# A change to a kernel

A Trainium2 kernel in Tile for eight cores. Each change is traced through the code before it is run; then its result is given, and at the end why.

## The inputs

From the reference program:

~~~python
D_MODEL = 1024
BATCH = 1
SEQ = 1024
DEPTH = 1
HEAD_DIM = D_MODEL // 16
CONV_HEADS = 6
POOL_GROUPS = 4
SGU_HEADS = 6
CONV_W = CONV_HEADS * HEAD_DIM
POOL_W = POOL_GROUPS * HEAD_DIM
SGU_W = SGU_HEADS * HEAD_DIM
D_MIX = CONV_W + POOL_W + SGU_W
D_IN = 3 * CONV_W + POOL_W + 2 * SGU_W
CONV_K = 3
POOL_WINDOWS = (2, 4, 8, 16)
CHUNK = 128
N_EXPERTS = 32
N_GROUPS = 4
EXPERTS_PER_GROUP = N_EXPERTS // N_GROUPS
TOP_K = 2
D_FF = D_MODEL // 2
ROW_BLOCK = 128
ADA_CHUNKS = 6
DEEPNORM_ALPHA = (2 * DEPTH) ** 0.25
DEEPNORM_BETA = (8 * DEPTH) ** -0.25
LN_EPS = 1e-5
kernel_name = "hybrid_conv_pool_sgu_grouped_moe_deepnorm"
_drawn_inputs = setup_float32
def setup_float32(seed: int = 0) -> dict:
    key = jax.random.key(0)
    ks = jax.random.split(key, 24)
    f32 = jnp.float32
    nrm = lambda k, shape, sc: jax.random.normal(k, shape, f32) * sc
    L, D = DEPTH, D_MODEL
    return {
        "x": nrm(ks[0], (BATCH, SEQ, D), 1.0),
        "c": nrm(ks[1], (BATCH, D), 1.0),
        "w_ada": nrm(ks[2], (L, D, ADA_CHUNKS * D), 0.5 * D ** -0.5),
        "b_ada": nrm(ks[3], (L, ADA_CHUNKS * D), 0.01),
        "w_in": nrm(ks[4], (L, D, D_IN), D ** -0.5),
        "conv_w": nrm(ks[5], (L, CONV_K, CONV_W), CONV_K ** -0.5),
        "conv_b": nrm(ks[6], (L, CONV_W), 0.01),
        "pool_w": nrm(ks[7], (L, POOL_GROUPS, HEAD_DIM, HEAD_DIM), HEAD_DIM ** -0.5),
        "pool_scale": 1.0 + nrm(ks[8], (L, POOL_W), 0.1),
        "sgu_ln_g": 1.0 + nrm(ks[9], (L, SGU_W), 0.01),
        "sgu_ln_b": nrm(ks[10], (L, SGU_W), 0.01),
        "sgu_w": nrm(ks[11], (L, SGU_HEADS, CHUNK, CHUNK), CHUNK ** -0.5),
        "sgu_b": 1.0 + nrm(ks[12], (L, SGU_HEADS, CHUNK), 0.01),
        "w_out": nrm(ks[13], (L, D_MIX, D), DEEPNORM_BETA * D_MIX ** -0.5),
        "ln1_g": 1.0 + nrm(ks[14], (L, D), 0.01),
        "ln1_b": nrm(ks[15], (L, D), 0.01),
        "w_router": nrm(ks[16], (D, N_EXPERTS), D ** -0.5),
        "b_router": nrm(ks[17], (N_EXPERTS,), 0.01),
        "w_gate": nrm(ks[18], (L, N_EXPERTS, D, D_FF), D ** -0.5),
        "w_up": nrm(ks[19], (L, N_EXPERTS, D, D_FF), D ** -0.5),
        "w_down": nrm(ks[20], (L, N_EXPERTS, D_FF, D), DEEPNORM_BETA * D_FF ** -0.5),
        "ln2_g": 1.0 + nrm(ks[21], (L, D), 0.01),
        "ln2_b": nrm(ks[22], (L, D), 0.01),
    }
def setup_float32(seed=0):
    import zlib
    import numpy as np
    out = dict(_drawn_inputs(seed))
    spreads = {}
    factors = {'b_ada': 3.76,
     'conv_b': 23.793,
     'pool_scale': 6.601,
     'sgu_ln_g': 23.529,
     'sgu_ln_b': 37.513,
     'sgu_b': 25.058,
     'ln1_g': 4.267,
     'ln1_b': 4.443,
     'b_router': 5.821,
     'ln2_g': 170.983,
     'ln2_b': 172.814}
    for name, (base, spread) in spreads.items():
        noise = np.random.default_rng([zlib.crc32(name.encode()), seed]).standard_normal(out[name].shape)
        drawn = base * np.exp(spread * noise) if base else spread * noise
        out[name] = __import__('jax').numpy.asarray(drawn.astype(out[name].dtype))
    for name, factor in factors.items():
        out[name] = (out[name] * factor).astype(out[name].dtype)
    return out
def setup_inputs():
    return {k: jnp.asarray(v).astype(jnp.bfloat16) for k, v in setup_float32(0).items()}
~~~

## The kernel

This version passes the check below. Parts that the changes do not touch are left out, as marked.

~~~python
import numpy as np
import concourse.bass as bass
from concourse import mybir
BF = mybir.dt.bfloat16
F32 = mybir.dt.float32
U32 = mybir.dt.uint32
I32 = mybir.dt.int32
ALU = mybir.AluOpType
ACTF = mybir.ActivationFunctionType
ALPHA = 2.0 ** 0.25
EPS = 1e-5
ALL = [list(range(8))]
def input_shard_spec():
    c = ("core_a", "core_b", "hbm")
    return {
        "w_ada": (None, None, c),
        "b_ada": (None, c),
        "w_gate": (None, c, None, None),
        "w_up": (None, c, None, None),
        "w_down": (None, c, None, None),
    }
def kernel(tc, ins, outs):
    nc = tc.nc
    out = outs[0]
    V, S, G, PE, SP = nc.vector, nc.scalar, nc.gpsimd, nc.tensor, nc.sync
# ... lines 26 to 40 left out
    tab_d = nc.inline_tensor(tab_np, name="tab_c")
    cnt_d = nc.inline_tensor(cnt_np, name="cnt_c")
    rcw_d = nc.inline_tensor(rcw_np, name="rcw_c")
    hd = nc.dram_tensor("hd", [1024, 1024], BF)
    yd = [nc.dram_tensor(f"yd{h}", [1152, 512], BF) for h in range(2)]
    pid = nc.partition_id()
    SYNC = mybir.DependencyInfo(mybir.DependencyClass.Sync, mybir.DependencyReason.DATA)
    X = mybir.AxisListType.X
    with tc.sbuf_pool(name="wp", bufs=1) as wp, tc.sbuf_pool(name="cp", bufs=1) as cp:
        wall = wp.tile([128, 4, 12288], BF, name="wall")
        wflat = wall[:].rearrange("p e f -> p (e f)")
        ji = cp.tile([128, 128], I32, name="ji")
        jf = cp.tile([128, 128], F32, name="jf")
        idf = cp.tile([128, 128], F32, name="idf")
        idb = cp.tile([128, 128], BF, name="idb")
        tri = cp.tile([128, 128], BF, name="tri")
        trige = cp.tile([128, 128], BF, name="trige")
        onesb = cp.tile([128, 128], BF, name="onesb")
        onesf = cp.tile([128, 128], F32, name="onesf")
        iota1 = cp.tile([128, 128], BF, name="iota1")
        pcol = cp.tile([128, 1], F32, name="pcol")
        tab = cp.tile([128, 8], F32, name="tab")
        cnt = cp.tile([128, 2, 16], F32, name="cnt")
        rcw = cp.tile([128, 2], F32, name="rcw")
        pka = cp.tile([16, 128], BF, name="pka")
        pk = cp.tile([32, 128], BF, name="pk")
        pkaT = cp.tile([128, 16], F32, name="pkaT")
        pkT = cp.tile([128, 32], F32, name="pkT")
        xa = cp.tile([128, 1024], BF, name="xa")
        ada_all = cp.tile([128, 8, 6], F32, name="ada_all")
        adac = ada_all[:].rearrange("p a b -> p (a b)")
        A2 = cp.tile([128, 8], F32, name="A2")
        B2 = cp.tile([128, 8], F32, name="B2")
        wrp = cp.tile([128, 8, 32], F32, name="wrp")
        rbias = cp.tile([1, 32], F32, name="rbias")
        meta = cp.tile([128, 4], F32, name="meta")
        metaA = cp.tile([128, 8, 4], F32, name="metaA")
        lrow = [cp.tile([128, 1024], BF, name=f"lrow{i}") for i in range(4)]
        l1g, l1b, l2g, l2b = lrow
        g2bc = cp.tile([128, 1024], F32, name="g2bc")
        dmy = cp.tile([1, 8], F32, name="dmy")
        mp_cm = tc.sbuf_pool(name="mp", bufs=1)
        mp = mp_cm.__enter__()
        xhl = mp.tile([16, 1024], BF, name="xhl")
        wa = wall[:, 2, 0:6144].rearrange("p (k f) -> p k f", k=8)
        winA = wall[:, 3, 0:9216].rearrange("p (k f) -> p k f", k=8)
        winB = mp.tile([128, 8, 1024], BF, name="winB")
        wout = mp.tile([128, 8, 1024], BF, name="wout")
        wsn = mp.tile([128, 6, 128], BF, name="wsn")
        wsT = mp.tile([128, 6, 128], BF, name="wsT")
        pw = mp.tile([128, 2, 128], BF, name="pw")
        sgb = mp.tile([1, 6, 128], BF, name="sgb")
        sg_g = mp.tile([128, 384], BF, name="sg_g")
        sg_b = mp.tile([128, 384], BF, name="sg_b")
        wrf = mp.tile([128, 8, 32], BF, name="wrf")
        brr = mp.tile([1, 32], BF, name="brr")
        lnr = wall[0:1, 1, 0:4096].rearrange("p (i f) -> p i f", i=4)
        wl = []
        def load(o, i, lag=3):
            d = SP.dma_start(out=o, in_=i)
            if len(wl) >= lag:
                tc.add_manual_dep(d.ins, wl[-lag].ins.name, SYNC, reason="load throttle")
            wl.append(d)
        SP.dma_start(out=pka[0:8, :], in_=ins["c"][0].rearrange("(r q) -> r q", q=128))
        SP.dma_start(out=pka[8:14, :], in_=ins["b_ada"][0].rearrange("(r q) -> r q", q=128))
# ... lines 106 to 108 left out
        xf = ins["x"][0]
        S.dma_start(out=xa[:], in_=xf[bass.ds(pid * 128, 128), :])
        S.dma_start(out=xhl[:], in_=xf[bass.ds((pid * 128 + 1008) % 1024, 16), :])
        for i, nm in enumerate(("ln1_g", "ln1_b", "ln2_g", "ln2_b")):
            S.dma_start(out=lnr[:, i], in_=ins[nm][0:1])
        S.dma_start(out=pk[0:8, :], in_=ins["ln1_g"][0].rearrange("(r q) -> r q", q=128))
        S.dma_start(out=pk[8:16, :], in_=ins["ln1_b"][0].rearrange("(r q) -> r q", q=128))
        S.dma_start(out=pk[16:25, :], in_=ins["conv_w"][0].rearrange("k (r q) -> (k r) q", q=128))
        S.dma_start(out=pk[25:28, :], in_=ins["conv_b"][0].rearrange("(r q) -> r q", q=128))
        S.dma_start(out=pk[28:30, :], in_=ins["pool_scale"][0].rearrange("(r q) -> r q", q=128))
        C_L1G, C_L1B, C_CW, C_CB, C_PS = 0, 8, 16, 25, 28
        S.dma_start(out=tab[:], in_=tab_d[bass.ds(pid, 1), :].to_broadcast([128, 8]))
        S.dma_start(out=cnt[:].rearrange("p a b -> p (a b)"), in_=cnt_d[bass.ds(pid, 1)].rearrange("o p f -> (o p) f"))
        S.dma_start(out=rcw[:], in_=rcw_d[:, :])
        S.dma_start(out=wsn[:], in_=ins["sgu_w"][0].rearrange("h t s -> (h t) s").rearrange("(p j) s -> p j s", j=6))
        V.memset(pw[:], 0.0)
        for g in range(4):
            h = g % 2
            S.dma_start(out=pw[64 * h:64 * h + 64, g // 2, 64 * h:64 * h + 64], in_=ins["pool_w"][0, g])
        S.dma_start(out=sgb[:], in_=ins["sgu_b"][0:1])
        S.dma_start(out=sg_g[:], in_=ins["sgu_ln_g"][0:1].to_broadcast([128, 384]))
        S.dma_start(out=sg_b[:], in_=ins["sgu_ln_b"][0:1].to_broadcast([128, 384]))
        S.dma_start(out=wrf[:], in_=ins["w_router"].rearrange("(k p) f -> p k f", p=128))
        S.dma_start(out=brr[:], in_=ins["b_router"].rearrange("(o f) -> o f", o=1))
        w_in = ins["w_in"][0].rearrange("(k p) f -> p k f", p=128)
        load(winB[:, :, 640:1024], w_in[:, :, 1792:2176])
        load(winB[:, :, 0:256], w_in[:, :, 1152:1408])
        load(winB[:, :, 256:640], w_in[:, :, 1408:1792])
        load(winA[:, :, 384:768], w_in[:, :, 384:768])
        load(winA[:, :, 768:1152], w_in[:, :, 768:1152])
        load(winA[:, :, 0:384], w_in[:, :, 0:384])
        w_o = ins["w_out"][0].rearrange("(k p) f -> p k f", p=128)
        for hf in range(2):
# ... lines 142 to 153 left out
        ii = cp.tile([128, 128], I32, name="ii")
        G.iota(ii[:], pattern=[[1, 128]], base=1, channel_multiplier=0)
        V.tensor_copy(iota1[:], ii[:])
        pi = cp.tile([128, 1], I32, name="pi")
        G.iota(pi[:], pattern=[[0, 1]], base=0, channel_multiplier=1)
        V.tensor_copy(pcol[:], pi[:])
        ndump = cp.tile([128, 1], F32, name="ndump")
        mhalf = cp.tile([128, 1], F32, name="mhalf")
        V.memset(mhalf[:], -0.5)
        dumpc = cp.tile([128, 1], F32, name="dumpc")
        i4 = cp.tile([128, 4], F32, name="i4")
# ... lines 165 to 167 left out
        with tc.psum_pool(name="pmix", bufs=1) as ps:
            def pt(shape, dt, nm):
                return ps.tile(shape, dt, name=nm, tag="t", bufs=2)
# ... lines 171 to 173 left out
            csil = mp.tile([128, 8], F32, name="csil")
            c2 = mp.tile([128, 8, 2], BF, name="c2")
# ... lines 176 to 179 left out
            xT = mp.tile([128, 8, 144], BF, name="xT", tag="dg")
# ... lines 181 to 187 left out
            adps = ps.tile([128, 6, 2], F32, name="adps", tag="a")
# ... lines 189 to 191 left out
            ada_o = mp.tile([128, 6], F32, name="ada_o")
            ada_t = mp.tile([128, 6], F32, name="ada_t")
# ... lines 194 to 212 left out
            sc1 = mp.tile([128, 8], F32, name="sc1")
            hf32 = mp.tile([128, 8, 144], F32, name="hf32", tag="bigA")
            hT = mp.tile([128, 8, 144], BF, name="hT")
            hL = mp.tile([128, 8, 144], BF, name="hL")
# ... lines 217 to 225 left out
            def wcol(col, n, k):
                return winA[:, k, col:col + n] if col < 1152 else winB[:, k, col - 1152:col - 1152 + n]
            def zblk(dst, col, n0, n, lo):
                for k in range(8):
                    PE.matmul(dst, wcol(col, 128, k), hT[:, k, n0:n0 + n], start=(k == 0), stop=(k == 7 and not lo))
                    if lo:
                        PE.matmul(dst, wcol(col, 128, k), hL[:, k, n0:n0 + n], start=False, stop=(k == 7))
            vps = ps.tile([128, 384], F32, name="vps", tag="z", bufs=3)
# ... lines 234 to 236 left out
            vst = mp.tile([128, 6], F32, name="vst")
            vag = mp.tile([128, 2], F32, name="vag")
            vrs = mp.tile([128, 1], F32, name="vrs")
            vn = mp.tile([128, 384], F32, name="vn", tag="vn")
            vb = mp.tile([128, 384], BF, name="vb")
            vbl = mp.tile([128, 384], BF, name="vbl")
# ... lines 243 to 251 left out
            pps = ps.tile([128, 2, 144], F32, name="pps", tag="z", bufs=3)
            for b in range(2):
                zblk(pps[:, b], 1152 + 128 * b, 0, 144, True)
            pz = mp.tile([128, 2, 144], F32, name="pz")
            S.copy(pz[:], pps[:])
            G.tensor_scalar(pz[:, :, 0:16], pz[:, :, 0:16], tab[:, 0:1], None, ALU.mult)
            s2 = mp.tile([128, 2, 144], F32, name="s2")
            s4 = mp.tile([128, 2, 144], F32, name="s4")
            s8 = mp.tile([128, 144], F32, name="s8")
            s16 = mp.tile([128, 144], F32, name="s16")
# ... lines 262 to 265 left out
            plf = mp.tile([128, 2, 128], F32, name="plf")
# ... lines 267 to 271 left out
            plb = mp.tile([128, 2, 128], BF, name="plb")
            plbl = mp.tile([128, 2, 128], BF, name="plbl")
# ... lines 274 to 276 left out
            yT = mp.tile([128, 8, 128], BF, name="yT")
            yL = mp.tile([128, 5, 128], BF, name="yL")
            ups = ps.tile([128, 3, 128], F32, name="ups", tag="z", bufs=3)
            for b in range(3):
                zblk(ups[:, b], 1408 + 128 * b, 16, 128, True)
            us = mp.tile([128, 3, 128], F32, name="us", tag="gcs")
            ys = mp.tile([128, 3, 128], F32, name="ys")
            S.copy(us[:], ups[:])
            for hh in range(2):
                mps = ps.tile([128, 3, 128], F32, name="mps", tag="m")
# ... lines 287 to 295 left out
            gcps = ps.tile([128, 3, 144], F32, name="gcps", tag="z", bufs=3)
            for b in range(3):
                zblk(gcps[:, b], 384 + 128 * b, 0, 144, False)
            gcs = mp.tile([128, 3, 144], F32, name="gcs", tag="gcs")
            S.copy(gcs[:], gcps[:])
            xcps = ps.tile([128, 3, 144], F32, name="xcps", tag="z", bufs=3)
            for b in range(3):
                zblk(xcps[:, b], 768 + 128 * b, 0, 144, False)
            tt = mp.tile([128, 3, 144], F32, name="tt")
            V.tensor_mul(tt[:], gcs[:], xcps[:])
            V.tensor_scalar(tt[:, :, 0:16], tt[:, :, 0:16], tab[:, 0:1], None, ALU.mult)
            cv = mp.tile([128, 3, 128], F32, name="cv", tag="vn")
# ... lines 308 to 312 left out
            plps = ps.tile([128, 2, 128], F32, name="plps", tag="m")
# ... lines 314 to 316 left out
            yp = mp.tile([128, 2, 128], F32, name="yp")
# ... lines 318 to 321 left out
            gbps = ps.tile([128, 3, 128], F32, name="gbps", tag="z", bufs=3)
# ... lines 323 to 325 left out
            sc2 = mp.tile([128, 8], F32, name="sc2")
# ... lines 327 to 330 left out
            g1bc = mp.tile([128, 1024], F32, name="g1bc", tag="bigA")
            A2bc = mp.tile([128, 1024], F32, name="A2bc")
            B2bc = mp.tile([128, 1024], F32, name="B2bc")
            for dst, src, base in ((g1bc, adac, 16), (A2bc, A2, 0), (B2bc, B2, 0), (g2bc, adac, 40)):
                for hf in range(2):
                    dg = mp.tile([128, 4, 128], F32, name="dg", tag="dg")
                    for k in range(4):
                        c = base + 4 * hf + k
                        G.tensor_scalar(dg[:, k], idf[:], src[:, c:c + 1], None, ALU.mult)
                    rps = pt([128, 512], F32, "rps")
                    PE.matmul(rps[:], onesf[:], dg[:].rearrange("p a b -> p (a b)"), start=True, stop=True)
                    S.copy(dst[:, 512 * hf:512 * hf + 512], rps[:])
            wr32 = mp.tile([128, 8, 32], F32, name="wr32")
            G.tensor_copy(wr32[:], wrf[:])
            G.tensor_mul(wrp[:], wr32[:], A2[:].unsqueeze(2).to_broadcast([128, 8, 32]))
            rbp = ps.tile([1, 32], F32, name="rbp", tag="a")
# ... lines 347 to 349 left out
            xh = cp.tile([128, 1024], F32, name="xh")
            r1 = mp.tile([128, 1024], F32, name="r1")
            h2b = cp.tile([128, 1024], BF, name="h2b")
            st1 = mp.tile([128, 2, 6], F32, name="st1")
            for hf in range(2):
                ops_ = ps.tile([128, 512], F32, name="ops_", tag="z", bufs=3)
# ... lines 356 to 363 left out
            ag1 = mp.tile([128, 2], F32, name="ag1")
            rs1 = mp.tile([128, 1], F32, name="rs1")
            nm1 = mp.tile([128, 1], F32, name="nm1")
# ... lines 367 to 377 left out
        for e in range(4):
# ... lines 379 to 387 left out
            if e == 2:
                czero = cp.tile([128, 512], BF, name="czero")
# ... lines 390 to 396 left out
        ep = ep_cm.__enter__()
        with tc.collective(replica_groups=ALL, shared_outs=[hd[:, :]], sems=1, stream="h") as cc:
# ... lines 399 to 401 left out
        x1h = ep.tile([128, 1024], BF, name="x1h")
        x1l = ep.tile([128, 1024], BF, name="x1l")
        x1f = ep.tile([128, 1024], F32, name="x1f", tag="r2")
        with tc.psum_pool(name="prt", bufs=1) as ps:
            xhT = ep.tile([128, 8, 128], F32, name="xhT")
            for hf in range(2):
                tps = ps.tile([128, 4, 128], F32, name="tps2", tag="t", bufs=2)
# ... lines 409 to 412 left out
            lps = ps.tile([128, 32], F32, name="lps", tag="l")
# ... lines 414 to 416 left out
            mx = ep.tile([128, 1], F32, name="mx")
            ee = ep.tile([128, 4, 8], F32, name="ee")
            V.tensor_reduce(mx[:], lps[:], X, ALU.max, negate=True)
            S.activation(ee[:].rearrange("p a b -> p (a b)"), lps[:], ACTF.Exp, bias=mx[:])
            t8 = ep.tile([128, 4, 8], F32, name="t8")
            for g in range(4):
                V.max(t8[:, g], ee[:, g])
            gs = ep.tile([128, 8], F32, name="gs")
            V.memset(gs[:], -1.0)
            V.tensor_add(gs[:, 0:4], t8[:, :, 0], t8[:, :, 1])
            gm = ep.tile([128, 8], F32, name="gm")
            gi = ep.tile([128, 8], U32, name="gi")
            V.max(gm[:], gs[:])
            V.max_index(gi[:], gm[:], gs[:])
            gif = ep.tile([128, 1], F32, name="gif")
            V.tensor_copy(gif[:], gi[:, 0:1])
            gsel = ep.tile([128, 4], F32, name="gsel")
            V.tensor_scalar(gsel[:], i4[:], gif[:], None, ALU.is_equal)
            em = ep.tile([128, 4, 8], F32, name="em")
            V.tensor_mul(em[:], ee[:], gsel[:].unsqueeze(2).to_broadcast([128, 4, 8]))
            em2 = em[:].rearrange("p a b -> p (a b)")
            tm = ep.tile([128, 8], F32, name="tm")
            tix = ep.tile([128, 8], U32, name="tix")
# ... lines 440 to 442 left out
            sm = ep.tile([128, 1], F32, name="sm")
# ... lines 444 to 451 left out
            V.scalar_tensor_tensor(x1f[:], xh[:], ALPHA, l1g[:], ALU.mult, ALU.mult)
            V.scalar_tensor_tensor(x1f[:], l1b[:], ALPHA, x1f[:], ALU.mult, ALU.add)
            S.copy(x1h[:], x1f[:])
            V.tensor_sub(x1l[:], x1f[:], x1h[:])
            eb = tab[:, 1:5].unsqueeze(1).to_broadcast([128, 8, 4])
            a1 = ep.tile([128, 8, 4], F32, name="a1")
            a2 = ep.tile([128, 8, 4], F32, name="a2")
            M = ep.tile([128, 8, 4], F32, name="M")
            Mb = ep.tile([128, 8, 4], BF, name="Mb")
            W = ep.tile([128, 8, 4], F32, name="W")
# ... lines 462 to 466 left out
            rkps = ps.tile([128, 8, 4], F32, name="rkps", tag="l")
# ... lines 468 to 470 left out
            totps = ps.tile([128, 4], F32, name="totps", tag="l2")
# ... lines 472 to 476 left out
            rk = ep.tile([128, 8, 4], F32, name="rk")
            V.scalar_tensor_tensor(rk[:], rkps[:], 1.0, M[:], ALU.add, ALU.mult)
            tot = ep.tile([128, 4], F32, name="tot")
            S.copy(tot[:], totps[:])
        with tc.psum_pool(name="pex", bufs=1) as ps:
            def mkR(n, nm, bufs=1):
                t = ep.tile([128, n, 8, 5], BF, name=nm)
                V.memset(t[:], 1.0)
                V.tensor_copy(t[:, :, :, 0], pcol[:].unsqueeze(1).to_broadcast([128, n, 8]))
                V.tensor_scalar(t[:, :, :, 1], iota1[:, 0:8].unsqueeze(1).to_broadcast([128, n, 8]), -1.0, None, ALU.add)
                return t
            def dispatch(n, rks, Wv, R, sfx):
                whi = ep.tile([128, n, 8], F32, name="whi" + sfx)
                P = ep.tile([128, n, 8, 128], BF, name="P" + sfx)
                ips = ps.tile([128, n, 5], F32, name="ips" + sfx, tag="i")
                isb = ep.tile([128, n, 5], F32, name="isb" + sfx)
                tok = ep.tile([128, n], F32, name="tok" + sfx)
                gix = ep.tile([128, n], U32, name="gix" + sfx)
                six = ep.tile([128, n], U32, name="six" + sfx)
                wt = ep.tile([128, n], F32, name="wt" + sfx)
                V.tensor_copy(R[:, :, :, 3], Wv)
                V.tensor_sub(R[:, :, :, 4], Wv, R[:, :, :, 3])
                for e in range(n):
                    for b in range(8):
                        V.tensor_scalar(P[:, e, b], iota1[:], rks(e)[:, b:b + 1], None, ALU.is_equal)
                    for b in range(8):
                        PE.matmul(ips[:, e], P[:, e, b], R[:, e, b], start=(b == 0), stop=(b == 7))
                V.tensor_copy(isb[:], ips[:])
                V.scalar_tensor_tensor(tok[:], isb[:, :, 1], 128.0, isb[:, :, 0], ALU.mult, ALU.add)
                V.tensor_copy(gix[:], tok[:])
                V.tensor_add(wt[:], isb[:, :, 3], isb[:, :, 4])
                V.scalar_tensor_tensor(tok[:], isb[:, :, 2], ndump[:], tok[:], ALU.mult, ALU.add)
                V.tensor_scalar(six[:], tok[:], dumpc[:], None, ALU.add)
                xgs = []
                for e in range(n):
                    xg = ep.tile([128, 1024], BF, name="xg" + sfx, tag="xg", bufs=5)
                    G.indirect_dma_start(out=xg[:], out_offset=None, in_=hd[:, :],
                                         in_offset=bass.IndirectOffsetOnAxis(ap=gix[:, e:e + 1], axis=0))
                    xgs.append(xg)
                return xgs, wt, six
            def gateup(xg, wslice):
                xps = ps.tile([128, 8, 128], BF, name="xps2", tag="t", bufs=2)
                for k in range(8):
                    PE.transpose(xps[:, k], xg[:, 128 * k:128 * k + 128], idb[:])
                XT = ep.tile([128, 8, 128], BF, name="XT", bufs=2)
                S.copy(XT[:], xps[:])
                aT = ep.tile([128, 4, 128], BF, name="aT", bufs=2)
                for fh in range(2):
                    gu = ps.tile([128, 2, 2, 128], F32, name="gu", tag="g", bufs=3)
                    for m in range(2):
                        for f in range(2):
                            for k in range(8):
                                PE.matmul(gu[:, m, f], wslice(m * 4096 + k * 512 + (2 * fh + f) * 128, 128), XT[:, k], start=(k == 0), stop=(k == 7))
                    sg = ep.tile([128, 2, 128], F32, name="sg", bufs=2)
                    S.activation(sg[:], gu[:, 0], ACTF.Silu)
                    V.tensor_mul(aT[:, 2 * fh:2 * fh + 2], sg[:], gu[:, 1])
                return aT
            def down(aT, wt, six, wslice):
                for hf in range(2):
                    ysb = ep.tile([128, 512], BF, name="ysb", bufs=6)
                    yps = ps.tile([128, 512], F32, name="yps", tag="y", bufs=2)
                    for f in range(4):
                        PE.matmul(yps[:], aT[:, f], wslice(8192 + f * 1024 + 512 * hf, 512), start=(f == 0), stop=(f == 3))
                    V.scalar_tensor_tensor(ysb[:], yps[:], wt, g2bc[:, 512 * hf:512 * hf + 512], ALU.mult, ALU.mult)
                    G.indirect_dma_start(out=yd[hf][:, :], out_offset=bass.IndirectOffsetOnAxis(ap=six, axis=0),
                                         in_=ysb[:], in_offset=None, compute_op=ALU.add)
            R4 = mkR(4, "R4")
            R1 = mkR(1, "R1")
            xgs, wts, sixs = dispatch(4, lambda e: rk[:, :, e], W[:].rearrange("p b e -> p e b"), R4, "s")
            nbe = ep.tile([128, 4], F32, name="nbe")
            cum = ep.tile([128, 5], F32, name="cum")
            V.tensor_scalar(nbe[:], tot[:], 128.0, None, ALU.is_gt)
            for b in range(2, 8):
                V.scalar_tensor_tensor(nbe[:], tot[:], 128.0 * b, nbe[:], ALU.is_gt, ALU.add)
# ... lines 551 to 553 left out
            qv = ep.tile([128, 1], F32, name="qv")
            V.memset(qv[:], 0.0)
            def overflow():
                sA = ep.tile([128, 4], F32, name="sA")
                sB = ep.tile([128, 4], F32, name="sB")
                V.tensor_scalar(sA[:], cum[:, 0:4], qv[:], None, ALU.is_le)
                V.tensor_scalar(sB[:], cum[:, 1:5], qv[:], None, ALU.is_gt)
                V.tensor_mul(sA[:], sA[:], sB[:])
                t8a = ep.tile([128, 8, 4], F32, name="t8a")
                rkq = ep.tile([128, 8], F32, name="rkq")
                Wq = ep.tile([128, 8], F32, name="Wq")
                offq = ep.tile([128, 1], F32, name="offq")
                eq = ep.tile([128, 1], F32, name="eq")
                eqi = ep.tile([128, 1], I32, name="eqi")
                sbc = sA[:].unsqueeze(1).to_broadcast([128, 8, 4])
                V.tensor_mul(t8a[:], rk[:], sbc)
                V.tensor_reduce(rkq[:], t8a[:], X, ALU.add)
                V.tensor_mul(t8a[:], W[:], sbc)
                V.tensor_reduce(Wq[:], t8a[:], X, ALU.add)
                V.tensor_mul(sB[:], sA[:], cum[:, 0:4])
                V.tensor_reduce(offq[:], sB[:], X, ALU.add)
                V.tensor_sub(offq[:], qv[:], offq[:])
                V.tensor_scalar(offq[:], offq[:], 1.0, 128.0, ALU.add, ALU.mult)
                V.tensor_scalar(rkq[:], rkq[:], offq[:], None, ALU.subtract)
                V.tensor_mul(sB[:], sA[:], i4[:])
                V.tensor_reduce(eq[:], sB[:], X, ALU.add)
                V.tensor_scalar(eqi[:], eq[:], 12288.0, None, ALU.mult)
                V.tensor_scalar(qv[:], qv[:], 1.0, None, ALU.add)
                er = PE.value_load(eqi[0:1, 0:1], min_val=0, max_val=3 * 12288)
                return rkq, Wq, er
            rkq, Wq, er0 = overflow()
            xgq, wtq, sixq = dispatch(1, lambda e: rkq[:], Wq[:].unsqueeze(1), R1, "q")
            nov = ep.tile([128, 1], I32, name="nov")
# ... lines 587 to 589 left out
            xall = xgs + xgq
            wf = [wst(0), wst(1), wst(2), wst(3), wdy(er0)]
            wv = [wts[:, e:e + 1] for e in range(4)] + [wtq[:, 0:1]]
            sv = [sixs[:, e:e + 1] for e in range(4)] + [sixq[:, 0:1]]
            prev = None
            for i in range(5):
                aT = gateup(xall[i], wf[i])
                if prev is not None:
                    down(prev, wv[i - 1], sv[i - 1], wf[i - 1])
                prev = aT
            down(prev, wv[4], sv[4], wf[4])
            nloop = nc.values_load(nov[0:1, 0:1], min_val=0, max_val=32)
            with tc.For_i(0, nloop, 1):
                rkl, Wl, erl = overflow()
                xgl, wtl, sixl = dispatch(1, lambda e: rkl[:], Wl[:].unsqueeze(1), R1, "q")
                aTl = gateup(xgl[0], wdy(erl))
                down(aTl, wtl[:, 0:1], sixl[:, 0:1], wdy(erl))
        yall = ep.tile([128, 2, 8, 512], BF, name="yall")
        for hf in range(2):
# ... lines 609 to 612 left out
        with tc.psum_pool(name="pfin", bufs=1) as ps:
            st2 = ep.tile([128, 2, 6], F32, name="st2")
            sps = []
            for hf in range(2):
                sp_ = ps.tile([128, 512], F32, name="sps", bufs=2)
# ... lines 618 to 625 left out
            ag2 = ep.tile([128, 2], F32, name="ag2")
            rs2 = ep.tile([128, 1], F32, name="rs2")
            nm2 = ep.tile([128, 1], F32, name="nm2")
            ob = ep.tile([128, 1024], BF, name="ob")
            r2 = ep.tile([128, 1024], F32, name="r2", tag="r2")
# ... lines 631 to 643 left out
        oall = ep.tile([128, 8, 1024], BF, name="oall")
        with tc.collective(replica_groups=ALL, shared_outs=[oall[:]], sems=1, stream="o") as cc:
            (recv,) = cc.sems
            inc = cc.remote_dma_broadcast_einops(oall[:], ob[:], remote_sem=recv, repeat="R p f -> S p R f")
            cc.wait_inc(recv, inc, acquire=[oall[:]])
        SP.dma_start(out=out[0].rearrange("(r p) f -> p r f", p=128), in_=oall[:])
        ep_cm.__exit__(None, None, None)
~~~

## The check

Each version is built for the chip and then run in the instruction-level simulator with its race detector on. The run must end, and the outputs must be finite and agree with the reference within bounds. A version can fail by a data race, a semaphore race, a deadlock, NaN or inf, wrong values, a read of memory that it has not written, or a refusal by the build. The simulator fills memory that was never written with NaN and refuses most reads of bytes that still belong to an earlier tile. Tile gives a tile its slot at its first write; tiles of one tag take their slots in the order in which the code first writes them, while other ready work may be reordered; a deadlock over slots is found when the kernel is built. The race detector takes semaphore waits and drains, with what follows from them, as order. Queue order serves between TensorE's matmuls and transposes, except in the row-tile case below; on another engine it does not order a compute instruction's write after an earlier compute instruction's read, whatever the distance. It also counts as data races, when nothing orders them, two engines on one PSUM bank and 32-partition quadrant, reads included; two matmuls from different row tiles of one tiling mode into one bank and quadrant; and two Pool instructions in which different Q7 cores both read or both write the same 16 partitions, the cores being counted from each operand's start partition. A wait on an engine's compute instruction covers its earlier compute instructions. Most reads of SBUF or PSUM bytes last written under another tensor's name are refused, padding included.

## Change 1, to the kernel above

~~~diff
--- before.py
+++ after.py
@@ -1,4 +1,5 @@
 import numpy as np
+from concourse.libnrt import PhysicalAddress, get_dma_mask_from_physical, logical_to_physical_core_id
 import concourse.bass as bass
 from concourse import mybir
 BF = mybir.dt.bfloat16
@@ -44,6 +45,7 @@
     hd = nc.dram_tensor("hd", [1024, 1024], BF)
     yd = [nc.dram_tensor(f"yd{h}", [1152, 512], BF) for h in range(2)]
     pid = nc.partition_id()
+    QB = 32
     SYNC = mybir.DependencyInfo(mybir.DependencyClass.Sync, mybir.DependencyReason.DATA)
     X = mybir.AxisListType.X
     with tc.sbuf_pool(name="wp", bufs=1) as wp, tc.sbuf_pool(name="cp", bufs=1) as cp:
@@ -107,36 +109,35 @@
         for a, b in ((0, 3), (3, 6), (6, 8)):
             load(wa[:, a:b], w_ada[:, a:b])
         xf = ins["x"][0]
-        S.dma_start(out=xa[:], in_=xf[bass.ds(pid * 128, 128), :])
-        S.dma_start(out=xhl[:], in_=xf[bass.ds((pid * 128 + 1008) % 1024, 16), :])
+        SP.dma_start(out=xa[:], in_=xf[bass.ds(pid * 128, 128), :])
+        SP.dma_start(out=xhl[:], in_=xf[bass.ds((pid * 128 + 1008) % 1024, 16), :])
         for i, nm in enumerate(("ln1_g", "ln1_b", "ln2_g", "ln2_b")):
-            S.dma_start(out=lnr[:, i], in_=ins[nm][0:1])
-        S.dma_start(out=pk[0:8, :], in_=ins["ln1_g"][0].rearrange("(r q) -> r q", q=128))
-        S.dma_start(out=pk[8:16, :], in_=ins["ln1_b"][0].rearrange("(r q) -> r q", q=128))
-        S.dma_start(out=pk[16:25, :], in_=ins["conv_w"][0].rearrange("k (r q) -> (k r) q", q=128))
-        S.dma_start(out=pk[25:28, :], in_=ins["conv_b"][0].rearrange("(r q) -> r q", q=128))
-        S.dma_start(out=pk[28:30, :], in_=ins["pool_scale"][0].rearrange("(r q) -> r q", q=128))
+            SP.dma_start(out=lnr[:, i], in_=ins[nm][0:1])
+        SP.dma_start(out=pk[0:8, :], in_=ins["ln1_g"][0].rearrange("(r q) -> r q", q=128))
+        SP.dma_start(out=pk[8:16, :], in_=ins["ln1_b"][0].rearrange("(r q) -> r q", q=128))
+        SP.dma_start(out=pk[16:25, :], in_=ins["conv_w"][0].rearrange("k (r q) -> (k r) q", q=128))
+        SP.dma_start(out=pk[25:28, :], in_=ins["conv_b"][0].rearrange("(r q) -> r q", q=128))
+        SP.dma_start(out=pk[28:30, :], in_=ins["pool_scale"][0].rearrange("(r q) -> r q", q=128))
         C_L1G, C_L1B, C_CW, C_CB, C_PS = 0, 8, 16, 25, 28
-        S.dma_start(out=tab[:], in_=tab_d[bass.ds(pid, 1), :].to_broadcast([128, 8]))
-        S.dma_start(out=cnt[:].rearrange("p a b -> p (a b)"), in_=cnt_d[bass.ds(pid, 1)].rearrange("o p f -> (o p) f"))
-        S.dma_start(out=rcw[:], in_=rcw_d[:, :])
-        S.dma_start(out=wsn[:], in_=ins["sgu_w"][0].rearrange("h t s -> (h t) s").rearrange("(p j) s -> p j s", j=6))
+        SP.dma_start(out=tab[:], in_=tab_d[bass.ds(pid, 1), :].to_broadcast([128, 8]))
+        SP.dma_start(out=cnt[:].rearrange("p a b -> p (a b)"), in_=cnt_d[bass.ds(pid, 1)].rearrange("o p f -> (o p) f"))
+        SP.dma_start(out=rcw[:], in_=rcw_d[:, :])
+        SP.dma_start(out=wsn[:], in_=ins["sgu_w"][0].rearrange("h t s -> (h t) s").rearrange("(p j) s -> p j s", j=6))
         V.memset(pw[:], 0.0)
         for g in range(4):
             h = g % 2
-            S.dma_start(out=pw[64 * h:64 * h + 64, g // 2, 64 * h:64 * h + 64], in_=ins["pool_w"][0, g])
-        S.dma_start(out=sgb[:], in_=ins["sgu_b"][0:1])
-        S.dma_start(out=sg_g[:], in_=ins["sgu_ln_g"][0:1].to_broadcast([128, 384]))
-        S.dma_start(out=sg_b[:], in_=ins["sgu_ln_b"][0:1].to_broadcast([128, 384]))
-        S.dma_start(out=wrf[:], in_=ins["w_router"].rearrange("(k p) f -> p k f", p=128))
-        S.dma_start(out=brr[:], in_=ins["b_router"].rearrange("(o f) -> o f", o=1))
+            SP.dma_start(out=pw[64 * h:64 * h + 64, g // 2, 64 * h:64 * h + 64], in_=ins["pool_w"][0, g])
+        SP.dma_start(out=sgb[:], in_=ins["sgu_b"][0:1])
+        SP.dma_start(out=sg_g[:], in_=ins["sgu_ln_g"][0:1].to_broadcast([128, 384]))
+        SP.dma_start(out=sg_b[:], in_=ins["sgu_ln_b"][0:1].to_broadcast([128, 384]))
+        SP.dma_start(out=wrf[:], in_=ins["w_router"].rearrange("(k p) f -> p k f", p=128))
+        SP.dma_start(out=brr[:], in_=ins["b_router"].rearrange("(o f) -> o f", o=1))
         w_in = ins["w_in"][0].rearrange("(k p) f -> p k f", p=128)
-        load(winB[:, :, 640:1024], w_in[:, :, 1792:2176])
-        load(winB[:, :, 0:256], w_in[:, :, 1152:1408])
-        load(winB[:, :, 256:640], w_in[:, :, 1408:1792])
-        load(winA[:, :, 384:768], w_in[:, :, 384:768])
-        load(winA[:, :, 768:1152], w_in[:, :, 768:1152])
-        load(winA[:, :, 0:384], w_in[:, :, 0:384])
+        for c0, n in ((1792, 384), (1152, 256), (1408, 384), (384, 384), (768, 384), (0, 384)):
+            for kh in range(2):
+                ks = slice(4 * kh, 4 * kh + 4)
+                dst = winA[:, ks, c0:c0 + n] if c0 < 1152 else winB[:, ks, c0 - 1152:c0 - 1152 + n]
+                load(dst, w_in[:, ks, c0:c0 + n])
         w_o = ins["w_out"][0].rearrange("(k p) f -> p k f", p=128)
         for hf in range(2):
             for kh in range(2):
@@ -331,14 +332,23 @@
             g1bc = mp.tile([128, 1024], F32, name="g1bc", tag="bigA")
             A2bc = mp.tile([128, 1024], F32, name="A2bc")
             B2bc = mp.tile([128, 1024], F32, name="B2bc")
-            for dst, src, base in ((g1bc, adac, 16), (A2bc, A2, 0), (B2bc, B2, 0), (g2bc, adac, 40)):
+            cols = mp.tile([128, 4, 8], F32, name="cols")
+            G.tensor_copy(cols[:, 0], adac[:, 16:24])
+            G.tensor_copy(cols[:, 1], A2[:])
+            G.tensor_copy(cols[:, 2], B2[:])
+            G.tensor_copy(cols[:, 3], adac[:, 40:48])
+            cps = pt([32, 128], F32, "cps")
+            PE.transpose(cps[:], cols[:].rearrange("p a b -> p (a b)"), idf[:])
+            chl = mp.tile([32, 2, 128], BF, name="chl")
+            V.tensor_copy(chl[:, 0], cps[:])
+            V.tensor_sub(chl[:, 1], cps[:], chl[:, 0])
+            rows = wall[0:2, 1, 4096:8192]
+            for h in range(2):
+                S.dma_start(out=rows[h:h + 1].rearrange("o (r q) -> o r q", q=128), in_=chl[:, h].unsqueeze(0))
+            for i, dst in enumerate((g1bc, A2bc, B2bc, g2bc)):
                 for hf in range(2):
-                    dg = mp.tile([128, 4, 128], F32, name="dg", tag="dg")
-                    for k in range(4):
-                        c = base + 4 * hf + k
-                        G.tensor_scalar(dg[:, k], idf[:], src[:, c:c + 1], None, ALU.mult)
                     rps = pt([128, 512], F32, "rps")
-                    PE.matmul(rps[:], onesf[:], dg[:].rearrange("p a b -> p (a b)"), start=True, stop=True)
+                    PE.matmul(rps[:], onesb[0:2, :], rows[:, 1024 * i + 512 * hf:1024 * i + 512 * hf + 512], start=True, stop=True)
                     S.copy(dst[:, 512 * hf:512 * hf + 512], rps[:])
             wr32 = mp.tile([128, 8, 32], F32, name="wr32")
             G.tensor_copy(wr32[:], wrf[:])
@@ -449,10 +459,6 @@
                 inc = cc.remote_dma_broadcast_einops(metaA[:], meta[:], remote_sem=recv, repeat="R p f -> S p R f")
                 cc.wait_inc(recv, inc, acquire=[metaA[:]])
             S.activation(dmy[:, 3:4], tm[0:1, 0:1], ACTF.Silu)
-            V.scalar_tensor_tensor(x1f[:], xh[:], ALPHA, l1g[:], ALU.mult, ALU.mult)
-            V.scalar_tensor_tensor(x1f[:], l1b[:], ALPHA, x1f[:], ALU.mult, ALU.add)
-            S.copy(x1h[:], x1f[:])
-            V.tensor_sub(x1l[:], x1f[:], x1h[:])
             eb = tab[:, 1:5].unsqueeze(1).to_broadcast([128, 8, 4])
             a1 = ep.tile([128, 8, 4], F32, name="a1")
             a2 = ep.tile([128, 8, 4], F32, name="a2")
@@ -479,75 +485,72 @@
             tot = ep.tile([128, 4], F32, name="tot")
             S.copy(tot[:], totps[:])
         with tc.psum_pool(name="pex", bufs=1) as ps:
-            def mkR(n, nm, bufs=1):
-                t = ep.tile([128, n, 8, 5], BF, name=nm)
+            def mkR(nm):
+                t = ep.tile([128, 8, 5], BF, name=nm)
                 V.memset(t[:], 1.0)
-                V.tensor_copy(t[:, :, :, 0], pcol[:].unsqueeze(1).to_broadcast([128, n, 8]))
-                V.tensor_scalar(t[:, :, :, 1], iota1[:, 0:8].unsqueeze(1).to_broadcast([128, n, 8]), -1.0, None, ALU.add)
+                V.tensor_copy(t[:, :, 0], pcol[:].to_broadcast([128, 8]))
+                V.tensor_scalar(t[:, :, 1], iota1[:, 0:8], -1.0, None, ALU.add)
                 return t
-            def dispatch(n, rks, Wv, R, sfx):
-                whi = ep.tile([128, n, 8], F32, name="whi" + sfx)
-                P = ep.tile([128, n, 8, 128], BF, name="P" + sfx)
-                ips = ps.tile([128, n, 5], F32, name="ips" + sfx, tag="i")
-                isb = ep.tile([128, n, 5], F32, name="isb" + sfx)
-                tok = ep.tile([128, n], F32, name="tok" + sfx)
-                gix = ep.tile([128, n], U32, name="gix" + sfx)
-                six = ep.tile([128, n], U32, name="six" + sfx)
-                wt = ep.tile([128, n], F32, name="wt" + sfx)
-                V.tensor_copy(R[:, :, :, 3], Wv)
-                V.tensor_sub(R[:, :, :, 4], Wv, R[:, :, :, 3])
-                for e in range(n):
-                    for b in range(8):
-                        V.tensor_scalar(P[:, e, b], iota1[:], rks(e)[:, b:b + 1], None, ALU.is_equal)
-                    for b in range(8):
-                        PE.matmul(ips[:, e], P[:, e, b], R[:, e, b], start=(b == 0), stop=(b == 7))
+            def dispatch(ns, rke, We, R, sfx):
+                P = ep.tile([128, 8, ns], BF, name="P" + sfx)
+                ips = ps.tile([ns, 5], F32, name="ips", tag="i")
+                isb = ep.tile([ns, 5], F32, name="isb" + sfx)
+                tok = ep.tile([ns, 1], F32, name="tok" + sfx)
+                gix = ep.tile([ns, 1], U32, name="gix" + sfx)
+                six = ep.tile([ns, 1], U32, name="six" + sfx)
+                wt = ep.tile([ns, 1], F32, name="wt" + sfx)
+                V.tensor_copy(R[:, :, 3], We)
+                V.tensor_sub(R[:, :, 4], We, R[:, :, 3])
+                for b in range(8):
+                    V.tensor_scalar(P[:, b], iota1[:, 0:ns], rke[:, b:b + 1], None, ALU.is_equal)
+                for b in range(8):
+                    PE.matmul(ips[:], P[:, b], R[:, b], start=(b == 0), stop=(b == 7))
                 V.tensor_copy(isb[:], ips[:])
-                V.scalar_tensor_tensor(tok[:], isb[:, :, 1], 128.0, isb[:, :, 0], ALU.mult, ALU.add)
+                V.scalar_tensor_tensor(tok[:], isb[:, 1:2], 128.0, isb[:, 0:1], ALU.mult, ALU.add)
                 V.tensor_copy(gix[:], tok[:])
-                V.tensor_add(wt[:], isb[:, :, 3], isb[:, :, 4])
-                V.scalar_tensor_tensor(tok[:], isb[:, :, 2], ndump[:], tok[:], ALU.mult, ALU.add)
-                V.tensor_scalar(six[:], tok[:], dumpc[:], None, ALU.add)
-                xgs = []
-                for e in range(n):
-                    xg = ep.tile([128, 1024], BF, name="xg" + sfx, tag="xg", bufs=5)
-                    G.indirect_dma_start(out=xg[:], out_offset=None, in_=hd[:, :],
-                                         in_offset=bass.IndirectOffsetOnAxis(ap=gix[:, e:e + 1], axis=0))
-                    xgs.append(xg)
-                return xgs, wt, six
-            def gateup(xg, wslice):
-                xps = ps.tile([128, 8, 128], BF, name="xps2", tag="t", bufs=2)
+                V.tensor_add(wt[:], isb[:, 3:4], isb[:, 4:5])
+                V.scalar_tensor_tensor(tok[:], isb[:, 2:3], ndump[0:ns], tok[:], ALU.mult, ALU.add)
+                last = V.tensor_scalar(six[:], tok[:], dumpc[0:ns], None, ALU.add)
+                xg = ep.tile([ns, 1024], BF, name="xg" + sfx)
+                G.indirect_dma_start(out=xg[:], out_offset=None, in_=hd[:, :],
+                                     in_offset=bass.IndirectOffsetOnAxis(ap=gix[:, 0:1], axis=0))
+                return xg, wt, six, last, P
+            def gateup(ns, xg, wslice):
+                xps = ps.tile([128, 8, ns], BF, name="xps2", tag="t", bufs=2)
                 for k in range(8):
-                    PE.transpose(xps[:, k], xg[:, 128 * k:128 * k + 128], idb[:])
-                XT = ep.tile([128, 8, 128], BF, name="XT", bufs=2)
+                    PE.transpose(xps[:, k], xg[:, 128 * k:128 * k + 128], idb[0:ns, 0:ns])
+                XT = ep.tile([128, 8, ns], BF, name="XT", bufs=2)
                 S.copy(XT[:], xps[:])
-                aT = ep.tile([128, 4, 128], BF, name="aT", bufs=2)
+                aT = ep.tile([128, 4, ns], BF, name="aT", bufs=2)
                 for fh in range(2):
-                    gu = ps.tile([128, 2, 2, 128], F32, name="gu", tag="g", bufs=3)
+                    gu = ps.tile([128, 2, 2, ns], F32, name="gu", tag="g", bufs=3)
                     for m in range(2):
                         for f in range(2):
                             for k in range(8):
                                 PE.matmul(gu[:, m, f], wslice(m * 4096 + k * 512 + (2 * fh + f) * 128, 128), XT[:, k], start=(k == 0), stop=(k == 7))
-                    sg = ep.tile([128, 2, 128], F32, name="sg", bufs=2)
+                    sg = ep.tile([128, 2, ns], F32, name="sg", bufs=2)
                     S.activation(sg[:], gu[:, 0], ACTF.Silu)
                     V.tensor_mul(aT[:, 2 * fh:2 * fh + 2], sg[:], gu[:, 1])
                 return aT
-            def down(aT, wt, six, wslice):
+            def down(ns, aT, wt, six, wslice):
                 for hf in range(2):
-                    ysb = ep.tile([128, 512], BF, name="ysb", bufs=6)
-                    yps = ps.tile([128, 512], F32, name="yps", tag="y", bufs=2)
+                    ysb = ep.tile([ns, 512], BF, name="ysb", bufs=6)
+                    yps = ps.tile([ns, 512], F32, name="yps", tag="y", bufs=2)
                     for f in range(4):
                         PE.matmul(yps[:], aT[:, f], wslice(8192 + f * 1024 + 512 * hf, 512), start=(f == 0), stop=(f == 3))
-                    V.scalar_tensor_tensor(ysb[:], yps[:], wt, g2bc[:, 512 * hf:512 * hf + 512], ALU.mult, ALU.mult)
-                    G.indirect_dma_start(out=yd[hf][:, :], out_offset=bass.IndirectOffsetOnAxis(ap=six, axis=0),
+                    V.scalar_tensor_tensor(ysb[:], yps[:], wt[:], g2bc[0:ns, 512 * hf:512 * hf + 512], ALU.mult, ALU.mult)
+                    G.indirect_dma_start(out=yd[hf][:, :], out_offset=bass.IndirectOffsetOnAxis(ap=six[:, 0:1], axis=0),
                                          in_=ysb[:], in_offset=None, compute_op=ALU.add)
-            R4 = mkR(4, "R4")
-            R1 = mkR(1, "R1")
-            xgs, wts, sixs = dispatch(4, lambda e: rk[:, :, e], W[:].rearrange("p b e -> p e b"), R4, "s")
+            Rs = [mkR(f"R{i}") for i in range(5)]
+            blk = [dispatch(128, rk[:, :, e], W[:, :, e], Rs[e], f"s{e}") for e in range(4)]
+            nthr = (1024 - 128) // QB
+            thr = ep.tile([128, nthr], F32, name="thr")
+            cmp_ = ep.tile([128, 4, nthr], F32, name="cmp")
             nbe = ep.tile([128, 4], F32, name="nbe")
             cum = ep.tile([128, 5], F32, name="cum")
-            V.tensor_scalar(nbe[:], tot[:], 128.0, None, ALU.is_gt)
-            for b in range(2, 8):
-                V.scalar_tensor_tensor(nbe[:], tot[:], 128.0 * b, nbe[:], ALU.is_gt, ALU.add)
+            V.tensor_scalar(thr[:], iota1[:, 0:nthr], float(QB), 128.0 - QB, ALU.mult, ALU.add)
+            V.tensor_tensor(cmp_[:], tot[:].unsqueeze(2).to_broadcast([128, 4, nthr]), thr[:].unsqueeze(1).to_broadcast([128, 4, nthr]), ALU.is_gt)
+            V.tensor_reduce(nbe[:], cmp_[:], X, ALU.add)
             V.memset(cum[:], 0.0)
             for e in range(4):
                 V.tensor_add(cum[:, e + 1:e + 2], cum[:, e:e + 1], nbe[:, e:e + 1])
@@ -573,7 +576,7 @@
                 V.tensor_mul(sB[:], sA[:], cum[:, 0:4])
                 V.tensor_reduce(offq[:], sB[:], X, ALU.add)
                 V.tensor_sub(offq[:], qv[:], offq[:])
-                V.tensor_scalar(offq[:], offq[:], 1.0, 128.0, ALU.add, ALU.mult)
+                V.tensor_scalar(offq[:], offq[:], float(QB), 128.0, ALU.mult, ALU.add)
                 V.tensor_scalar(rkq[:], rkq[:], offq[:], None, ALU.subtract)
                 V.tensor_mul(sB[:], sA[:], i4[:])
                 V.tensor_reduce(eq[:], sB[:], X, ALU.add)
@@ -582,28 +585,31 @@
                 er = PE.value_load(eqi[0:1, 0:1], min_val=0, max_val=3 * 12288)
                 return rkq, Wq, er
             rkq, Wq, er0 = overflow()
-            xgq, wtq, sixq = dispatch(1, lambda e: rkq[:], Wq[:].unsqueeze(1), R1, "q")
+            blk.append(dispatch(QB, rkq, Wq, Rs[4], "q"))
             nov = ep.tile([128, 1], I32, name="nov")
             V.tensor_scalar(nov[:], cum[:, 4:5], -1.0, 0.0, ALU.add, ALU.max)
             wst = lambda e: (lambda off, n: wflat[:, e * 12288 + off:e * 12288 + off + n])
             wdy = lambda er: (lambda off, n: wflat[:, bass.ds(er + off, n)])
-            xall = xgs + xgq
             wf = [wst(0), wst(1), wst(2), wst(3), wdy(er0)]
-            wv = [wts[:, e:e + 1] for e in range(4)] + [wtq[:, 0:1]]
-            sv = [sixs[:, e:e + 1] for e in range(4)] + [sixq[:, 0:1]]
+            nsl = [128, 128, 128, 128, QB]
+            with tc.issue_after(blk[4][3].ins):
+                V.scalar_tensor_tensor(x1f[:], xh[:], ALPHA, l1g[:], ALU.mult, ALU.mult)
+                V.scalar_tensor_tensor(x1f[:], l1b[:], ALPHA, x1f[:], ALU.mult, ALU.add)
+                V.tensor_copy(x1h[:], x1f[:])
+                V.tensor_sub(x1l[:], x1f[:], x1h[:])
             prev = None
             for i in range(5):
-                aT = gateup(xall[i], wf[i])
+                aT = gateup(nsl[i], blk[i][0], wf[i])
                 if prev is not None:
-                    down(prev, wv[i - 1], sv[i - 1], wf[i - 1])
+                    down(nsl[i - 1], prev, blk[i - 1][1], blk[i - 1][2], wf[i - 1])
                 prev = aT
-            down(prev, wv[4], sv[4], wf[4])
-            nloop = nc.values_load(nov[0:1, 0:1], min_val=0, max_val=32)
+            down(QB, prev, blk[4][1], blk[4][2], wf[4])
+            nloop = nc.values_load(nov[0:1, 0:1], min_val=0, max_val=2048 // QB)
             with tc.For_i(0, nloop, 1):
                 rkl, Wl, erl = overflow()
-                xgl, wtl, sixl = dispatch(1, lambda e: rkl[:], Wl[:].unsqueeze(1), R1, "q")
-                aTl = gateup(xgl[0], wdy(erl))
-                down(aTl, wtl[:, 0:1], sixl[:, 0:1], wdy(erl))
+                xgl, wtl, sixl, _, _ = dispatch(QB, rkl, Wl, Rs[4], "q")
+                aTl = gateup(QB, xgl, wdy(erl))
+                down(QB, aTl, wtl, sixl, wdy(erl))
         yall = ep.tile([128, 2, 8, 512], BF, name="yall")
         for hf in range(2):
             with tc.collective(replica_groups=ALL, shared_outs=[yall[:, hf]], sems=1, stream=f"y{hf}") as cc:
@@ -641,10 +647,25 @@
                     S.activation(r2[:, sl], sps[hf][:], ACTF.Identity, bias=nm2[:], scale=rs2[:])
                     G.tensor_mul(r2[:, sl], r2[:, sl], l2g[:, sl])
                     G.tensor_add(ob[:, sl], r2[:, sl], l2b[:, sl])
-        oall = ep.tile([128, 8, 1024], BF, name="oall")
-        with tc.collective(replica_groups=ALL, shared_outs=[oall[:]], sems=1, stream="o") as cc:
-            (recv,) = cc.sems
-            inc = cc.remote_dma_broadcast_einops(oall[:], ob[:], remote_sem=recv, repeat="R p f -> S p R f")
-            cc.wait_inc(recv, inc, acquire=[oall[:]])
-        SP.dma_start(out=out[0].rearrange("(r p) f -> p r f", p=128), in_=oall[:])
+        oall = wall[:, 0, 0:8192].rearrange("p (h r f) -> p h r f", h=2, r=8)
+        def route(phys, logical, node):
+            dst = logical_to_physical_core_id(logical - logical % 8, node, trn_type="TRN2")
+            return PhysicalAddress.from_phys(dst), get_dma_mask_from_physical(phys, dst)
+        with tc.collective(replica_groups=ALL, shared_outs=[oall[:, 0], oall[:, 1]], sems=2, stream="o") as cc:
+            for arm in tc.SwitchCoreId([mybir.EngineType.Pool], n=256):
+                node = arm.node_id_4
+                rank = arm.logical % 8
+                to, mask = route(int(arm) % 128, arm.logical, node)
+                for hf in range(2):
+                    cc.remote_dma(oall[:, hf, rank], ob[:, 512 * hf:512 * hf + 512], remote_sem=cc.sems[hf],
+                                  pid=to.pnc, routing_id=to.rid, dma_engine_mask=mask)
+                if rank == 0:
+                    total = 0
+                    for r in range(8):
+                        lg = arm.logical + r
+                        total += route(logical_to_physical_core_id(lg, node, trn_type="TRN2"), lg, node)[1].bit_count()
+                    for hf in range(2):
+                        cc.wait_inc(cc.sems[hf], total, acquire=[oall[:, hf]])
+        for hf in range(2):
+            SP.dma_start(out=out[0].rearrange("(r p) f -> p r f", p=128)[:, :, 512 * hf:512 * hf + 512], in_=oall[:, hf])
         ep_cm.__exit__(None, None, None)
~~~

### Trace

1. The hunks in order.
- Import of routing helpers; `QB = 32`.
- Small loads move from the ACT queue to SP. They touch xa, xhl, lnr, pk, tab, cnt, rcw, wsn, pw, sgb, sg_g, sg_b, wrf and brr.
- Each `w_in` load splits in two along k, into winA and winB.
- The diagonal broadcast becomes `cols`, a transpose into `cps` (tag "t"), a hi/lo pair `chl`, a DMA into `rows` in wall, and a K=2 matmul. Tag "dg" loses its second tile.
- x1f/x1h/x1l move later, under `tc.issue_after`.
- `dispatch`, `gateup` and `down` take a slot count; overflow blocks shrink from 128 to 32 slots. Tags "i", "t", "g", "y" and thr, cmp_ and nbe change.
- `oall` becomes a view of wall. The broadcast becomes a send to rank 0 in `SwitchCoreId` arms with two semaphores, and the output store splits in two.

2. SP loads. The destinations are unchanged. `V.memset(pw[:], 0.0)` still precedes the pw DMAs in code, so Tile orders that write after write. The throttle `wl[-lag]` waits on an earlier DMA on the same queue, and nothing earlier depends on a later load, so no cycle forms. Data cannot change with the issuing queue, since each reader waits on its DMA's completion semaphore.

3. Split w_in loads. The first trip has c0=1792, n=384 and gives winB columns 640:1024 for k 0:4, then 4:8. The second, c0=1152, n=256, gives 0:256. A middle trip, c0=1408, gives 256:640. The c0=384, 768 and 0 trips give winA 384:768, 768:1152 and 0:384. Both buffers are covered for all eight k.

4. `cols`. Rows i=0..3 hold adac 16:24, A2, B2 and adac 40:48, matching the old bases 16, 0, 0, 40 with 4*hf+k in 0..7. `PE.transpose(cps[:], ...)` takes [128, 32] fp32 to [32, 128] fp32 with `idf`, so row 8*i+k holds column k of source i. fp32 output of a transpose is legal. The four Pool copies start at partition 0, so each core serves its own partitions.

5. `chl`. `V.tensor_sub(chl[:, 1], cps[:], chl[:, 0])` has one PSUM input and one SBUF input, which is allowed, and output is to SBUF. The pair keeps about 16 significand bits. Could that flip a routing choice? A relative error near 2^-17 in g1bc shifts logits by about 1e-5; the top-2 gaps are not printed, but the zblk inputs with `lo` set are already hi/lo pairs of this accuracy. The effect is small.

6. The row DMA. The destination `rows[h:h + 1]` is one partition, viewed [1, 32, 128]. The source is `chl[:, h].unsqueeze(0)`, also [1, 32, 128], whose partition step sits in dim 1 behind a size-1 dim. Does that break addressing? The Trainium skill's DMA page says that the DGE takes the partition from dim 0 alone and applies later steps inside the row. Read literally, rows 1..31 would come from bytes past chl in partition 0. The same page measures the case with a real leading dim of partitions; here the leading count is 1, and dropping it leaves the 32 partitions in dim 0. Whether the builder drops it is not printed. This remains an open risk, not a shown failure.

7. `rows` storage. It is wall[0:2, 1, 4096:8192]; lnr is wall[0:1, 1, 0:4096], so the bytes are disjoint. Both partitions are fully written (32*128 = 4096) before the matmul. `load` of expert 1 would overwrite it; the expert loop stands later in the code and Tile tracks accesses to wall, so it waits for the matmuls.

8. Broadcast matmul. lhsT `onesb[0:2, :]` is [2, 128] and rhs is [2, 512]; both start at partition 0, and the output is [128, 512] fp32, one bank. The sum over two rows is hi + lo. For i=0, hf=0 the slice is 0:512; for i=3, hf=1 it is 3584:4096. g2bc is last, as before. Each output bank holds one matmul, so no two row tiles meet in it.

9. Space. Tag "dg" stays at xT's 2304 bytes. mp grows by cols (128) and chl (512). ep loses oall (16384) and whi. The full total cannot be formed from the printed lines, but growth is tiny. PSUM in pex is t 2, g 3, y 2, i 1, which makes 8 banks.

10. Static dispatch. `P[:, b]` is [128, ns] and `R[:, b]` is [128, 5], giving ips [ns, 5]. R column 2 stays 1.0 from the memset. Tag "i" has one slot, but each ips is freed by `V.tensor_copy(isb[:], ips[:])` before the next dispatch's matmuls in code order, so no slot cycle arises. Rs[0..4] are separate tiles; Rs[4] is rewritten per trip in columns 3 and 4 only.

11. Thresholds. nthr = 896/32 = 28 and thr = 32*j + 96 for j=1..28, that is 128..992. tot=128 gives 0 blocks, 129 gives 1, 161 gives 2 and 1024 gives 28. In `overflow`, offq = 128 + 32*(qv-off), so block 0 maps ranks 129..160 to 1..32, a middle block 14 maps 577..608, and block 27 maps 993..1024. An idle block has rkq negative, so no row matches and `six` falls to dumpc. The loop bound 64 exceeds the most possible, 55 of 56 blocks, for two full experts.

12. ns=32 paths. `PE.transpose(xps[:, k], xg..., idb[0:ns, 0:ns])` has K=32 at partition 0; all eight share one row tile. The count 32 is even, so bf16 pairs fill aligned words. gu groups finish one after another before the next `start`. `down` uses wt, g2bc[0:32] and yps, all at partition 0. Reads stay within the written [32, ...] shapes, so stale padding is never touched. The scatters repeat dump rows only across DMAs, which Tile orders through yd.

13. x1f. `issue_after` adds edges from the four V operations to `last`, an earlier instruction, so no cycle follows. x1f is still the first tile of tag "r2", and r2 follows after x1f's readers.

14. `oall` in wall. Peers write rank 0's wall[:, 0, 0:8192]. Do rank 0's weight reads finish first? `shared_outs=[oall[:, 0], oall[:, 1]]` names those bytes, so the section's ready signal depends on their earlier accessors, including the dynamic `wdy` reads. wall is one pool tile, and h, r, f = 2*8*512 = 8192 fits.

15. The send. Each rank sends [128, 512] twice to slot `oall[:, hf, rank]`; the eight slots are disjoint. Semaphore hf gets increments from eight sends, and rank 0 waits for the sum of the eight masks' bit counts, so reaching it needs every engine of every sender. The two halves have separate semaphores, so no increment can meet the other wait. One increment per mask engine matches the skill's account of participating engines.

16. Ranks 1..7. They receive nothing, and `SP.dma_start(out=..., in_=oall[:, hf])` stores expert weights there: written, finite, the same tensor name. If outputs of all cores were compared, this would be wrong values. Nothing printed says which core's output is compared. The explicit `rank == 0` arm treats the output as one taken from the first core.

17. Weighing. No race, deadlock or stale read follows from the printed lines. The two open risks are the unsqueezed SBUF source of step 6 and the unfilled outputs of step 16. The riskiest new access is the peers' write into wall, closed by `shared_outs=[oall[:, 0], oall[:, 1]]`. The forecast is a pass, with wrong values as the likeliest alternative.

Verdict before the run: it passes the check (chance of passing: 66 in 100).

### Result

The version was refused by the build.

~~~text
ValueError: Not enough space for pool "mp" with 85 kb per partition, max_allocated=0 in MemoryType.SB. There was 84.46875 kb per partition left
Pool allocated at kernel.py:98
~~~

## Trying a fix

The message says that "mp" needs 85 kb per partition while 84.46875 kb is left, an excess of 544 bytes. The change adds two tiles with slots of their own: `cols`, 4 * 8 * 4 = 128 bytes, and `chl`, 2 * 128 * 2 = 512 bytes. Without those 640 bytes the pool needs 84.375 kb and fits with 96 bytes to spare. Dropping the old `dg` returned nothing, because `xT` keeps tag "dg" at 8 * 144 * 2 = 2304 bytes. Step 9 counts the growth but not the room left. A repair must save at least 544 bytes, so moving `chl` alone is 32 bytes short. Tag "dg" suits both: the removed `dg` tiles took this slot at this point, and `cols` is finished before `chl` is written. In "ep" the printed sizes shrink, with `oall` gone.

~~~diff
--- before.py
+++ after.py
@@ -333,5 +333,5 @@
             A2bc = mp.tile([128, 1024], F32, name="A2bc")
             B2bc = mp.tile([128, 1024], F32, name="B2bc")
-            cols = mp.tile([128, 4, 8], F32, name="cols")
+            cols = mp.tile([128, 4, 8], F32, name="cols", tag="dg")
             G.tensor_copy(cols[:, 0], adac[:, 16:24])
             G.tensor_copy(cols[:, 1], A2[:])
@@ -340,5 +340,5 @@
             cps = pt([32, 128], F32, "cps")
             PE.transpose(cps[:], cols[:].rearrange("p a b -> p (a b)"), idf[:])
-            chl = mp.tile([32, 2, 128], BF, name="chl")
+            chl = mp.tile([32, 2, 128], BF, name="chl", tag="dg")
             V.tensor_copy(chl[:, 0], cps[:])
             V.tensor_sub(chl[:, 1], cps[:], chl[:, 0])
~~~

Both tiles fit the 2304-byte slot, so "mp" falls to 84.375 kb against 84.46875 kb. The slot goes from `xT` to `cols` to `chl`. The transpose is the last reader of `cols`, and `chl` is first written from its output `cps`, so no cycle forms. All bytes of each tile are written before they are read. What the build refusal may have hidden remains: the row DMA with `unsqueeze(0)` and the counts of the final sends. A pass is more likely than not. Chance of passing: 77 in 100.

The patched version was refused by the build.

~~~text
ValueError: I-651: neuron-cc cannot compile the DMA traced at kernel.py:347. Its source access pattern on chl_648 is [[1, 1], [256, 32], [1, 128]] ([step, count] in elements, after Bass reshaped it to match the other side), starting at element 0. Dim 0 has a step of 1, but dim 0 on SB visits partitions, which are 256 elements apart in this tensor. To stay inside one partition, make that partition dim 0 with a count of 1 and put the steps in later dims, for example tile[p : p + 1, :].rearrange("o (a b) -> o a b", b=...). To visit several partitions, step a multiple of 256 elements, or issue one DMA for each step of dim 0.
~~~

### A second try, on top of the first

The refusal of "mp" is gone, so the first cause held, and a second fault that it hid now shows: the risk that step 6 left open. The numbers belong to the source `chl[:, h].unsqueeze(0)` at h = 0. `chl` holds 2 * 128 = 256 elements per partition, so [256, 32] is the step over its 32 partitions, and the size-1 dim stands before it as [1, 1]. Dim 0 must be the one that visits partitions. The destination needs dim 0 for its one partition of `rows`, so one such pattern cannot serve both sides. The change set this off with its `rows` copy. One repair keeps one partition on each side of a DMA: row r of half h goes to columns 128r to 128r + 127. The printed final sends and stores keep 128 partitions in dim 0 and need nothing.

~~~diff
--- before.py
+++ after.py
@@ -345,5 +345,6 @@
             rows = wall[0:2, 1, 4096:8192]
             for h in range(2):
-                S.dma_start(out=rows[h:h + 1].rearrange("o (r q) -> o r q", q=128), in_=chl[:, h].unsqueeze(0))
+                for r in range(32):
+                    S.dma_start(out=rows[h:h + 1, 128 * r:128 * r + 128], in_=chl[r:r + 1, h])
             for i, dst in enumerate((g1bc, A2bc, B2bc, g2bc)):
                 for hf in range(2):
~~~

Each of the 64 DMAs moves [1, 128] to [1, 128], with a partition in dim 0 on both sides. Together they fill the 2 * 4096 elements of `rows` once, in the order that the matmul slices use. No tile is added, so the 84.375 kb stands. New is that one matmul depends on eight such DMAs, which Tile orders by semaphores. The final sends, their counts and the stores of ranks 1 to 7 are still unproved, but a pass is likelier. Chance of passing: 76 in 100.

The patched version passed the check.

The pass confirms that the two tiles fit in tag "dg" and that 64 one-partition DMAs fill `rows`; the patched version was not run on a chip. The patch cures both faults. It gives up the two-DMA copy, and `cols` and `chl` now share one slot with `xT`, whose handoffs the printed order already had for `dg`. No run tested moving only one of the two tiles.

## Why change 1 failed

The rule for the first fault comes from the message: a pool must fit in what the pools opened before it leave. The printed mp tiles without `cols` and `chl`, each tag at its largest tile and sizes padded to 32 bytes, sum to 86400 bytes. The spare bytes under the limit protected the earlier kernel there. The build refuses the version, so no program exists.

The second fault has its own rule, from the second message: dim 0 of an SBUF side of a DMA visits partitions, so its step must be a whole number of partitions unless its count is 1, and then later dims stay inside that partition. A source with 32 partitions behind a size-1 dim asks for both at once. Before the change, the diagonal matmuls built these broadcasts from `dg`, and no printed SBUF-to-SBUF DMA turned partitions into columns.

The trace in hindsight. Step 9 went wrong: "The full total cannot be formed from the printed lines, but growth is tiny." It priced the two tiles correctly and never compared them with a limit.

The mp total can be formed: 87040 bytes. `wall` takes 4·12288·2 = 98304, and the printed cp tiles come to 28032 with the same padding. Together that is 213376 bytes. The Trainium skill's SBUF page gives about 208 KiB usable, 212992 bytes, so the printed tiles alone are 384 over. The message implies 160 bytes more in use than this sum shows. Step 9's credit for `oall` belongs to ep, which does nothing for mp.

Step 6 named the right rule and then left it open, on the thought that dropping the leading size-1 dim "leaves the 32 partitions in dim 0". The second run decides it: the build kept that dim, as the destination's shape asks, and refused the DMA. Step 17 listed this risk and still forecast a pass, left the room in "mp" out of its open risks, and named wrong values as the likeliest alternative where both faults were build refusals. Its other risk, step 16's store from `oall` on every rank, is unchanged in the patched version, and the check accepted it.

To carry over. When a change adds tiles to a pool in a nearly full SBUF, add up that pool and those opened before it and still open in padded bytes, each tag at its largest tile times its bufs; removing a smaller tile of a shared tag frees nothing. When a DMA turns partitions into columns of one partition, look at dim 0 of both SBUF sides: a size-1 dim put in front of the partitions does not carry them.
